# A change to a kernel

A Trainium2 kernel in Tile. Each change is traced through the code before it is run; then its result is given, and at the end why.

## The inputs

From the reference program:

~~~python
D_MODEL = 1024
BATCH = 1
SEQ = 1024
DEPTH = 1
DEC_BATCH = 1
DEC_SEQ = 256
PAST_LEN = 128
D_PLE = 256
D_CONV = D_MODEL // 2
D_RWKV = D_MODEL // 2
HEAD_SIZE = 64
N_HEADS = D_RWKV // HEAD_SIZE
LORA_W = 64
LORA_A = 64
LORA_G = 128
D_FF = 11 * D_MODEL // 4
NORM_EPS = 1e-6
GN_EPS = HEAD_SIZE * 1e-5
IN_SIZES = (D_CONV, D_CONV, D_CONV, D_RWKV, D_RWKV, D_RWKV,
            LORA_W + LORA_A, LORA_W + LORA_A, LORA_G, D_MODEL, D_MODEL)
IN_COLS = sum(IN_SIZES)
kernel_name = 'hybrid_bidir_conv_rwkv7_encoder'
_drawn_inputs = setup_inputs
def setup_inputs(seed: int = 0) -> dict:
    key = jax.random.key(seed)
    ks = iter(jax.random.split(key, 48))
    L = DEPTH
    def nrm(shape, scale):
        return scale * jax.random.normal(next(ks), shape, jnp.float32)
    def gain(shape):
        return 1.0 + nrm(shape, 0.05)
    return {
        'x_prompt': nrm((BATCH, SEQ, D_MODEL), 1.0),
        'x_sample': nrm((DEC_BATCH, DEC_SEQ, D_MODEL), 1.0),
        'p_prompt': nrm((DEPTH, BATCH, SEQ, D_PLE), 1.0),
        'p_sample': nrm((DEPTH, DEC_BATCH, DEC_SEQ, D_PLE), 1.0),
        'norm_mix_pre': gain((L, D_MODEL)),
        'norm_mix_post': gain((L, D_MODEL)),
        'norm_ffn_pre': gain((L, D_MODEL)),
        'norm_ffn_post': gain((L, D_MODEL)),
        'norm_ple_post': gain((L, D_MODEL)),
        'w_in': nrm((L, D_MODEL, IN_COLS), D_MODEL ** -0.5),
        'conv_w': nrm((L, 3, D_CONV), 3 ** -0.5),
        'conv_b': nrm((L, D_CONV), 0.02),
        'w_branch_a': nrm((L, D_CONV, D_MODEL), D_CONV ** -0.5),
        'shift_mu': jax.random.uniform(next(ks), (L, 2, LORA_W + LORA_A), jnp.float32, 0.2, 0.8),
        'decay_w0': -3.0 + nrm((L, 2, D_RWKV), 1.5),
        'decay_w2': nrm((L, 2, LORA_W, D_RWKV), 0.1),
        'iclr_a0': nrm((L, 2, D_RWKV), 0.5),
        'iclr_a2': nrm((L, 2, LORA_A, D_RWKV), LORA_A ** -0.5),
        'gate_g2': nrm((L, LORA_G, D_RWKV), LORA_G ** -0.5),
        'k_k': 0.85 + nrm((L, D_RWKV), 0.05),
        'k_a': 1.0 + nrm((L, D_RWKV), 0.05),
        'r_k': nrm((L, N_HEADS, HEAD_SIZE), 0.1),
        'gn_w': gain((L, D_RWKV)),
        'gn_b': nrm((L, D_RWKV), 0.02),
        'w_branch_b': nrm((L, D_RWKV, D_MODEL), D_RWKV ** -0.5),
        'w_out': nrm((L, D_MODEL, D_MODEL), D_MODEL ** -0.5),
        'w_up': nrm((L, D_MODEL, 2 * D_FF), D_MODEL ** -0.5),
        'ffn_conv_w': nrm((L, 3, 2 * D_FF), 3 ** -0.5),
        'ffn_conv_b': nrm((L, 2 * D_FF), 0.02),
        'w_down': nrm((L, D_FF, D_MODEL), D_FF ** -0.5),
        'w_ple': nrm((L, D_PLE, D_MODEL), D_PLE ** -0.5),
        'w_ple_gate': nrm((L, D_MODEL, D_MODEL), D_MODEL ** -0.5),
    }
def setup_inputs(seed=0):
    import zlib
    import numpy as np
    out = dict(_drawn_inputs(seed))
    spreads = {}
    factors = {'conv_b': 4.466,
     'decay_w2': 3.699,
     'k_k': 3.633,
     'k_a': 3.395,
     'gn_w': 3.322,
     'gn_b': 8.0,
     'ffn_conv_b': 3.845}
    for name, (base, spread) in spreads.items():
        noise = np.random.default_rng([zlib.crc32(name.encode()), seed]).standard_normal(out[name].shape)
        drawn = base * np.exp(spread * noise) if base else spread * noise
        out[name] = __import__('jax').numpy.asarray(drawn.astype(out[name].dtype))
    for name, factor in factors.items():
        out[name] = (out[name] * factor).astype(out[name].dtype)
    return out
~~~

## The kernel

This version passes the check below. Parts that the changes do not touch are left out, as marked.

~~~python
import numpy as np
import concourse.bass as bass
import concourse.tile as tile
from concourse import mybir
F32 = mybir.dt.float32
F32R = mybir.dt.float32r
AF = mybir.ActivationFunctionType
ALU = mybir.AluOpType
PSUM = bass.MemoryType.PSUM
DRAM = bass.MemoryType.DRAM
D = 1024
T = 1280
# ... lines 13 to 54 left out
    def sb(self, pool, shape, dt=F32, tag=None, bufs=None):
        kw = {} if bufs is None else dict(bufs=bufs)
        return pool.tile(shape, dt, name=tag, tag=tag, **kw)
# ... lines 58 to 101 left out
def build(tc, I, O, dbg=None, upto=99):
    b = B(tc, I, O)
    nc = tc.nc
    sb = b.sb
# ... lines 106 to 192 left out
    class Block:
# ... lines 194 to 197 left out
        def load(self, _):
            self.raw = sb(wp, [128, 8, 128], F32, "raw", 2)
            SP.dma_start(self.raw, w_in(self.off).rearrange("(k p) m -> p k m", p=128))
        def split(self, _):
            self.w = sb(wp, [128, 8, 128], F32R, "wh", 2), sb(wp, [128, 8, 128], F32R, "wl", 2)
            A.copy(self.w[0], self.raw)
            yield
            self.low.tensor_tensor(self.w[1], self.raw, self.w[0].bitcast(F32), ALU.subtract)
        def units(self):
# ... lines 207 to 209 left out
            for (t0, n), po in zip(TTS, PADS):
                ps = sb(pmm, [128, 512], F32, "mm")[:, 0:n]
                for k in range(8):
                    mm3(ps, (hi[:, k, :], lo[:, k, :]), ucm(t0, n)(k), k, 7)
                    yield n / 512 * 0.65
# ... lines 215 to 217 left out
    class Pair:
# ... lines 219 to 225 left out
        def units(self):
            for x in self.blocks:
                x.begin()
            for p, q in ((0, 0), (1, 0), (0, 1), (0, 2), (1, 1), (1, 2)):
                x, (t0, n), po = self.blocks[p], TTS[q], PADS[q]
                ps = sb(pmm, [128, 512], F32, "mm")[:, 0:n]
                for k in range(8):
                    mm3(ps, (x.w[0][:, k, :], x.w[1][:, k, :]), ucm(t0, n)(k), k, 7)
                    yield n / 512 * 0.65
# ... lines 235 to 237 left out
    class VBlock:
# ... lines 239 to 248 left out
        def split(self, p):
            if p in (0, 3):
                hi, lo = sb(wp, [128, 4, 256], F32R, "wh", 2), sb(wp, [128, 4, 256], F32R, "wl", 2)
            elif p == 1:
                hi, lo = sb(wk, [128, 4, 256], F32R, "vh"), sb(wk, [128, 4, 256], F32R, "vl")
# ... lines 254 to 256 left out
            yield
            V.tensor_tensor(lo, self.raw[p], hi.bitcast(F32), ALU.subtract)
            self.w.append((hi, lo))
        def units(self):
            n = 0
            for par, i2 in [(0, 0), (0, 1), (0, 2), (1, 0), (0, 3), (0, 4)] + [(1, i2) for i2 in range(1, 5)]:
                ps = sb(pmm, [128, 2, 256], F32, "mm")
                for j in range(2):
                    tk = slice((2 * i2 + j) * 128, (2 * i2 + j + 1) * 128)
                    for k in range(8):
# ... lines 267 to 271 left out
                        yield 0.33
# ... lines 273 to 275 left out
    class Fill:
# ... lines 277 to 288 left out
        def split_next(self):
            if self.ns < len(self.q):
                x, p = self.q[self.ns]
                yield from x.split(p)
                self.ns += 1
                self.load_next()
        def unit(self):
            if self.cur is None:
# ... lines 297 to 299 left out
                self.todo = [self.split_next() for _ in range(goal - max(self.planned, self.ns))]
                self.planned = goal
                self.n = 0
            t = next(self.cur, None)
# ... lines 304 to 314 left out
        def prepare(self):
            if next(self.todo[0], self) is self:
# ... lines 317 to 334 left out
    def z_block(d):
# ... lines 336 to 341 left out
        def done():
# ... lines 343 to 346 left out
            for (s0, n), (po, _) in zip(SEQS, SEQP):
# ... lines 348 to 548 left out
    class Branch:
# ... lines 550 to 552 left out
        def load(self, _):
            self.raw = sb(wp, [128, 4, 128], F32, "raw", 2)
            SP.dma_start(self.raw, I[("w_branch_a", "w_branch_b")[self.which]][0, :, self.j * 128:(self.j + 1) * 128].rearrange("(k p) m -> p k m", p=128))
        def split(self, _):
            self.w = sb(wp, [128, 4, 128], F32R, "wh", 2), sb(wp, [128, 4, 128], F32R, "wl", 2)
            A.copy(self.w[0], self.raw)
            yield
# ... lines 560 to 566 left out
        def units(self):
            (hi, lo), th, j = self.w, self.th, self.j
            for q, (t0, n) in enumerate(TTS):
                xh, xl = br[self.which][q]
                ps = sb(pmm, [128, 512], F32, "mm")[:, 0:n]
                for k in range(4):
                    mm3(ps, (hi[:, k, :], lo[:, k, :]), (xh[:, k, :], xl[:, k, :]), k, 3)
                    yield n / 512 * 0.65
# ... lines 575 to 589 left out
    class Out:
# ... lines 591 to 597 left out
        def split(self, p):
# ... lines 599 to 603 left out
            yield
            V.tensor_tensor(lo, self.raw[p], hi.bitcast(F32), ALU.subtract)
        def units(self):
            for i in self.tiles:
                for h in ((self.h,) if self.parts else (0, 1)):
                    yield from half_out(i, h)
                    t = turns[i][h] if i in turns else None
                    if t is not None:
                        yield from to_u2(t)
    HALF = 3
    turns = {4: (None, 0), 5: (1, None), 6: (2, 3), 8: (4, 5), 9: (6, 7)}
    def half_out(i, h):
# ... lines 616 to 619 left out
        for k in range(8):
            hi, lo = br["wo", h, k // 4]
            mm3(ps, (MG[q][:, k, 0, tk], MG[q][:, k, 1, tk]), (hi[:, k % 4, :], lo[:, k % 4, :]), k, 7)
            yield 0.65
# ... lines 624 to 664 left out
    def to_u2(i):
# ... lines 666 to 672 left out
        for j in range(2):
            ps = sb(pmm, [128, 4, 128], F32, "mm")
            for k in range(4):
                PE.transpose(ps[:, k, :], xss[i][:, (4 * j + k) * 128:(4 * j + k + 1) * 128], ident)
                yield 0.11
# ... lines 678 to 730 left out
    go = fill.run
# ... lines 732 to 778 left out
    for i in range(NT):
# ... lines 780 to 805 left out
        if i in (2, 3):
            for _ in fill.split_next():
# ... lines 808 to 823 left out
            V.tensor_tensor(S1["g2"][1], raw, S1["g2"][0].bitcast(F32), ALU.subtract)
        go((0, 0, 0, 2.6, 2.6, 2.6, 2.5, 2.6, 2.6, 2.6)[i])
    close(p0)
    p1b = pool("p1b", 1, side="right")
    cs1 = sb(p1b, [128, 1300], F32, "cs1")
    SP.dma_start(cs1, I["consts"][:, C_SCAN:C_BO])
    def mix(n, jobs):
        for us, j in jobs:
            go(us)
            j()
        fill.until(n + 1)
    fill.until(2)
    lora_load(0)
    lora_load(1)
    fill.pace = 0.6
    js = [(0.7, lambda i=i: g_out(i)) for i in range(NT)]
    for d in range(2):
        js.insert(3 + 4 * d, (0.7, lambda d=d: lora_split(d)))
    mix(2, [(3.0, run_side)] + js)
    sel = S1["sel"] = sb(p1, [128, DC], F32, "g2h")[:, 0:128]
    SP.dma_start(sel, I["consts"][:, C_BO:C_WI])
    fill.pace = 0.85
    rates = lambda d, hp: [(0.9, lambda: lora(d, hp, 0)), (2.0, lambda: lora(d, hp, 1))]
    for hp in range(4):
        if hp > 0:
            rk_prep(hp - 1)
            mix(2 + 2 * hp, rates(0, hp - 1) + [(5.5, lambda: bonus(hp - 1)), (2.5, lambda: bonus_t(hp - 1))])
        mix(3 + 2 * hp, (rates(1, hp - 1) if hp > 0 else [(2.4, run_side)])
            + [(1.2, lambda: kk_sum(hp)), (3.6, lambda: kk_norm(hp))])
    rk_prep(3)
    for us, j in rates(0, 3) + [(4.5, lambda: bonus(3)), (1.5, lambda: bonus_t(3)), (2.5, lambda: lora(1, 3, 0)), (2.6, lambda: lora(1, 3, 1))]:
        go(us)
        j()
    go(8.0)
    run_side()
    close(p1b, p1, psm, pt)
    pg = pool("pg", 4, PSUM, waits="tile")
    pa = pool("pa", 1, PSUM, waits="tile")
    wg = pool("wg", 1, side="right", waits="tile")
    wk = pool("wk", 1, side="right", waits="tile")
    for tg in ("vh", "vl"):
        sb(wk, [128, 4, 256], F32R, tg)
    sb(wk, [128, 8, 128], F32, "K", 1)
    LS = [sb(wk, [128, 3, 8, 64], F32, f"LS{i}") for i in range(4)]
    ZL = {}
    MT = [sb(wk, [128, 8, 64], F32, f"MT{i}") for i in range(2)]
    steps = [(0, g) for g in range(10)] + [(1, g) for g in (7, 6, 5, 4, 3, 2, 1, 0, 9, 8)]
    N = len(steps)
    st = {}
    vv = lambda t, g, par: t[par, g * 128:(g + 1) * 128, :].rearrange("(c t) m -> t c m", c=2)
    u4 = lambda t: t.rearrange("p (h c) t -> p h c t", c=2)
    halves = [slice(0, 64), slice(64, 128)]
    def load_k(n):
        if n < N:
            d, g = steps[n]
            st[n] = dict(K=sb(wk, [128, 8, 128], F32, "K", 1))
            (G if n == 0 else SP).dma_start(st[n]["K"].rearrange("p (h c) x -> p h (c x)", c=2), d_bk[d][:, g, :].rearrange("(h p) x -> p h x", p=128))
    def load_l(n):
        if n < N:
            d, g = steps[n]
            c, q = (d_cq[nm, d][:, g * 128:(g + 1) * 128].rearrange("(h p) x -> p h x", p=128) for nm in "cq")
            L = [LS[n % 4][:, i].rearrange("p (h c) t -> p h (c t)", c=2) for i in range(3)]
            e = G if n == 0 else SP
            for par in range(2):
                e.dma_start(L[par][halves[par]], c[halves[par]])
            e.dma_start(L[2], q)
    load_k(0)
    load_l(0)
    load_l(1)
    def load_v(n):
        if n >= N:
            return
        d, g = steps[n]
        SV = st[n]["SV"] = sb(wk, [128, 2, 2, 4, 64], F32, "SV", 2)
        if n in (0, 8, 10, 18):
            for par in range(2):
                V.memset(SV[halves[par], chunks(n)[0], par], 0.0)
        for par in range(2):
            SP.dma_start(SV[halves[1 - par], :, par].rearrange("t c h v -> t c (h v)"), vv(d_v, g, par))
    def a_gram(n, h):
# ... lines 904 to 911 stand in the diff
            SP.dma_start(S["W"], I["consts"][:, C_WI:C_N].rearrange("p (c j) -> p c j", c=8))
        K, L, Zl, AT = S["K"], LS[n % 4], ZL[n % 3], S["AT"]
        bc = lambda c: cst[:, c:c + 64].unsqueeze(1).broadcast_to((128, 4, 64))
        MS, MQ = bc(C_MS[d]), bc(C_MQ[d])
        pss = [sb(pg, [128, 4, 128], F32, "g") for par in range(2)]
        us = slice(4 * h, 4 * h + 4)
        for u in range(4):
            for par in range(2):
                rw = halves[par]
                PE.matmul(pss[par][:, u, :], K[rw, 4 * h + u, :], L[rw, par::2 - par, 4 * h + u, :], start=True, stop=True)
        cc, qc = slice(0, 64), slice(64, 128)
        for par in range(2):
            rw, ow, co, qo, ps = halves[par], halves[1 - par], par * 64, (1 - par) * 64, pss[par]
            V.tensor_tensor(AT[rw, us], ps[rw, :, cc], MS[rw], ALU.mult)
            V.tensor_tensor(L[ow, par, us], ps[ow, :, cc], MS[ow], ALU.mult)
            V.tensor_tensor(Zl[:, par, us, qo:qo + 64], ps[:, :, qc], MQ, ALU.mult)
            if h == 1:
                for hh in range(2):
# ... lines 930 to 935 stand in the diff
            for par in range(2):
                PE.transpose(pss[par][:, u, :], K[halves[par], u, :], ident[halves[par], halves[par]])
        for par in range(2):
            A.copy(Zl[:, par, :, par * 64:par * 64 + 64], pss[par])
    def load_u(n):
        Ut = st[n]["U"] = sb(wk, [128, 32, 32], F32, "U", 2)
        for r in range(4):
            SP.dma_start(Ut[r * 32:(r + 1) * 32], st[n]["dA"])
    def b_inv(n):
        d, g = steps[n]
        S = st[n]
        Ut = S["U"]
        W = S["W"]
        for i in (range(31) if d == 0 else range(31, 0, -1)):
            cs = slice(0, i // 4 + 1) if d == 0 else slice(i // 4, 8)
            js = slice(i + 1, 32) if d == 0 else slice(0, i)
            nc_, nj = cs.stop - cs.start, js.stop - js.start
            tm = sb(wk, [128, 8, 32], F32, "tm", 1)
            G.tensor_tensor(tm[:, cs, js], W[:, cs, i:i + 1].broadcast_to((128, nc_, nj)),
                            Ut[:, i:i + 1, js].broadcast_to((128, nc_, nj)), ALU.mult)
            G.tensor_tensor(W[:, cs, js], W[:, cs, js], tm[:, cs, js], ALU.add)
    def quads(d):
        b1, b2 = (0, 1) if d == 0 else (1, 0)
        c1, c2 = slice(b1 * 32, b1 * 32 + 32), slice(b2 * 32, b2 * 32 + 32)
        r1 = [slice(par * 64 + b1 * 32, par * 64 + b1 * 32 + 32) for par in range(2)]
        r2 = [slice(par * 64 + b2 * 32, par * 64 + b2 * 32 + 32) for par in range(2)]
        return c1, c2, r1, r2
    def b_out(n):
        W = st[n]["W"]
        dW = st[n]["dW"] = dr.tile([32, 32, 32], F32, name="dW", tag="dW", bufs=2)
        for r in range(4):
            SP.dma_start(dW.rearrange("u (c r) j -> r u c j", r=4)[r], W[r * 32:(r + 1) * 32])
    def b_back(n):
        d, g = steps[n]
        Mt, dW = MT[n % 2], st[n]["dW"]
        c1, c2, r1, r2 = quads(d)
        if n in (0, 1, 10, 11):
            for par in range(2):
                V.memset(Mt[r2[par], :, c1], 0.0)
        for par in range(2):
            for h in range(2):
                q = par * 2 + h
                SP.dma_start(Mt[q * 32:q * 32 + 32, :, h * 32:h * 32 + 32], dW[q * 8:q * 8 + 8].rearrange("u s j -> s u j"))
    def b_d(n):
        d, g = steps[n]
        c1, c2, r1, r2 = quads(d)
        Dm = st[n]["D"] = sb(wk, [128, 8, 32], F32, "Dm", 1)
        for par in range(2):
            V.transpose(Dm[r1[par]], MT[n % 2][r1[par], :, c1])
    def b_x2(n):
        d, g = steps[n]
        S = st[n]
        c1, c2, r1, r2 = quads(d)
        ps = sb(pg, [128, 4, 128], F32, "g")[:, 0:2, :].rearrange("p a (b j) -> p (a b) j", j=32)
        X2 = S["X2"] = sb(wk, [128, 8, 32], F32, "X2", 1)
        for u in range(8):
            for par in range(2):
                PE.matmul(ps[r2[par], u, :], S["AT"][r1[par], u, c2], S["D"][r1[par], u, :], start=True, stop=True)
        for par in range(2):
            A.copy(X2[r2[par]], ps[r2[par]])
    def b_m21(n):
        d, g = steps[n]
        S, Mt = st[n], MT[n % 2]
        c1, c2, r1, r2 = quads(d)
        ps = sb(pg, [128, 4, 128], F32, "g")[:, 0:2, :].rearrange("p a (b j) -> p (a b) j", j=32)
        for u in range(8):
            for par in range(2):
                PE.matmul(ps[r1[par], u, :], S["X2"][r2[par], u, :], Mt[r2[par], u, c2], start=True, stop=True)
        for par in range(2):
            A.copy(Mt[r1[par], :, c2], ps[r1[par]])
    def chunks(n):
        return (0, 1) if steps[n][0] == 0 else (1, 0)
    def c_p1(n, ci):
        S, c = st[n], chunks(n)[ci]
        SV, L = S["SV"], LS[n % 4]
        ps1 = sb(pa, [128, 4, 64], F32, "p1")
        for hp in range(4):
            for par in range(2):
                rw = halves[par]
                PE.matmul(ps1[rw, hp, :], L[:, par, 2 * hp + c, :], SV[:, c, par, hp, :], start=True, stop=True)
        R = S["R"] = sb(wk, [128, 4, 64], F32, "R", 1)
        A.copy(R, ps1)
    def c_keep(n, ci):
        S, c = st[n], chunks(n)[ci]
        Sc = S["Sc"] = sb(wk, [128, 4, 64], F32, "Sc", 1)
        for par in range(2):
            A.copy(Sc[halves[par]], S["SV"][halves[par], c, par])
    def c_sa(n, ci):
        S, c = st[n], chunks(n)[ci]
        SV, Mt, L = S["SV"], MT[n % 2], LS[n % 4]
        ps2 = sb(pa, [128, 4, 64], F32, "p1")
        psy = S["psy"] = sb(pa, [128, 4, 64], F32, "y")
        for hp in range(4):
            for par in range(2):
                rw, ow = halves[par], halves[1 - par]
                PE.matmul(psy[ow, hp, :], L[rw, 2, 2 * hp + c, :], SV[rw, c, par, hp, :], start=hp == 0, stop=False, skip_group_check=True)
            for par in range(2):
                rw = halves[par]
                PE.matmul(ps2[rw, hp, :], Mt[rw, 2 * hp + c, :], S["R"][rw, hp, :], start=True, stop=True)
        for par in range(2):
            A.copy(SV[halves[par], c, par], ps2[halves[par]])
    def c_z(n, ci):
        d, g = steps[n]
        S, order = st[n], chunks(n)
        c = order[ci]
        SV, Zl, Sc, psy = S["SV"], ZL[n % 3], S["Sc"], S["psy"]
        P = pend[:, d, :, 2 * g + c].unsqueeze(2)
        if not (ci == 1 and n in (7, 9, 17, 19)):
            ps3 = sb(pa, [128, 4, 64], F32, "p1")
            nSV, nc_ = (SV, order[1]) if ci == 0 else (st[n + 1]["SV"], chunks(n + 1)[0])
            for hp in range(4):
                for par in range(2):
                    rw, co = halves[par], par * 64
                    PE.matmul(ps3[rw, hp, :], Zl[:, par, 2 * hp + c, co:co + 64], SV[:, c, par, hp, :], start=True, stop=True)
            V.tensor_tensor(Sc, ps3, Sc, ALU.add)
            for par in range(2):
                rw = halves[par]
                V.tensor_tensor(nSV[rw, nc_, par], Sc[rw], P[rw].broadcast_to((64, 4, 64)), ALU.mult)
        for hp in range(4):
            for par in range(2):
                ow, qo = halves[1 - par], (1 - par) * 64
                PE.matmul(psy[ow, hp, :], Zl[:, par, 2 * hp + c, qo:qo + 64], SV[:, c, par, hp, :], start=False, stop=hp == 3, skip_group_check=True)
        if ci == 0:
            S["Y"] = sb(wk, [128, 2, 4, 64], F32, "Y", 1)
        A.copy(S["Y"][:, c], psy)
        if ci == 1:
            for par in range(2):
                SP.dma_start(vv(d_y[d], g, par), S["Y"][halves[1 - par]].rearrange("t c h v -> t c (h v)"))
    gnw, gnb = sb(wg, [128, DC], F32, "gnw"), sb(wg, [128, DC], F32, "gnb")
    for t, nm in ((gnw, "gn_w"), (gnb, "gn_b")):
        for par in range(2):
            SP.dma_start(t[:, par * 256:(par + 1) * 256].rearrange("p (h v) -> p h v", v=64),
                         I[nm][0].rearrange("(h p v) -> p h v", p=2, v=64)[par].unsqueeze(0).broadcast_to((128, 4, 64)))
    gts = []
    def gn_load(g, which):
        if not gts:
            for tg in ("cvp", "cvy"):
                t = sb(wq, [128, 2, DC], F32, tg)
                gts.extend((t[:, 0], t[:, 1]))
        tk = slice(g * 128, (g + 1) * 128)
        for i in which:
            SP.dma_start(gts[i].rearrange("t (q m) -> t q m", q=2), (d_y[0], d_y[1], d_v, d_g)[i][:, tk, :].rearrange("q t m -> t q m"))
        return gts
    def group_norm(g, t4):
        tk = slice(g * 128, (g + 1) * 128)
        y, y2, v, q = t4
        h8 = lambda t: t.rearrange("p (h v) -> p h v", v=64)
        bc = lambda t: t.unsqueeze(2).broadcast_to((128, 8, 64))
        V.tensor_tensor(y, y, y2, ALU.add)
        yield
        mean = sb(wg, [128, 8], F32, "gm", 2)
        V.tensor_reduce(mean, h8(y), mybir.AxisListType.X, ALU.add)
# ... lines 1088 to 1094 stand in the diff
        var = sb(wg, [128, 8], F32, "gv", 2)
        V.tensor_reduce(var, h8(y2), mybir.AxisListType.X, ALU.add)
        V.tensor_scalar(var, var, 1.0 / 64, 64e-5, ALU.mult, ALU.add)
        yield
        s = sb(wg, [128, 8], F32, "grs")
        A.activation(s, var, AF.Sqrt)
        yield
        rs = b.newton(wg, var, s, 8, "gr", V)
        yield
        V.tensor_tensor(h8(y), h8(y), bc(rs), ALU.mult)
        yield
        V.tensor_tensor(y, y, gnw, ALU.mult)
        yield
        V.tensor_tensor(y, y, gnb, ALU.add)
        yield
        V.tensor_tensor(h8(v), h8(v), bc(bon[:, g, :]), ALU.mult)
        yield
        V.tensor_tensor(y, y, v, ALU.add)
        yield
# ... lines 1114 to 1134 stand in the diff
    load_v(0)
    load_v(1)
    b_out(0)
    b_back(0)
    go(18.0)
    b_d(0)
    go(2.0)
    gn = iter(())
    def gap(us, g=0):
        k = max(1, round(us / 0.8))
        for _ in range(k):
            fill.run(us * share / k)
            if g:
                next(gn, None)
    for n in range(N):
        share = max(0.0, fill.left - TAIL) / (N - n) / 18.6
        nx, nx2 = n + 1 < N, n + 2 < N
        run_side()
# ... lines 1153 to 1181 stand in the diff
        gap(1.0, 1)
        c_sa(n, 1)
        if nx:
            b_back(n + 1)
        gap(1.5, 1)
        c_z(n, 1)
# ... lines 1188 to 1197 stand in the diff
            gl_g = steps[n][1]
            gl_t = gn_load(gl_g, (0, 1, 3))
    gn_load(gl_g, (2,))
    close(wk, pa, pg)
    pt = pool("pt3", 4, PSUM)
    ab = pool("ab", 1, side="right")
    pair = lambda nm, n: (sb(ab, [128, 4, n], F32R, nm + "h"), sb(ab, [128, 4, n], F32R, nm + "l"))
    br[0] = [pair(f"yc{q}", n) for q, (t0, n) in enumerate(TTS)]
    br[1] = [pair(f"ob{q}", n) for q, (t0, n) in enumerate(TTS)]
    def stage_yc(i):
        yc = sb(ab, [128, T], F32, "aj", 3)
        SP.dma_start(yc, d_yc[i * 128:(i + 1) * 128, :])
        fs = []
        for q, (t0, n) in enumerate(TTS):
            fs += [lambda q=q, t0=t0, n=n: A.copy(br[0][q][0][:, i, :], yc[:, t0:t0 + n]),
                   lambda q=q, t0=t0, n=n: V.tensor_tensor(br[0][q][1][:, i, :], yc[:, t0:t0 + n], br[0][q][0][:, i, :].bitcast(F32), ALU.subtract)]
        return fs
    def rest(gen):
        return [lambda: next(gen, None) for _ in range(14)]
    ycs = [stage_yc(i) for i in range(3)]
    go(4.0)
    fill.pace = 0.3
    side(ycs[0] + [lambda: ycs.append(stage_yc(3))] + ycs[1] + [lambda: load_ob(0, 2)] + ycs[2] + [lambda: load_ob(2, 2)])
    side([lambda i=i: ycs[3][i]() for i in range(6)] + rest(group_norm(gl_g, gl_t)) + [lambda: load_ob(4, 4)])
    obs = {}
    def load_ob(i, n):
        while n > 0:
            if i < 4 or i == 6:
                o = sb(ab, [128, T], F32, "aj", 3) if i < 4 else sb(wq, [128, T], F32, "cvp")
                w, ts = 2, (o[:, 0:512], o[:, 512:1024])
            else:
                w, ts = 1, (sb(wq, [128, DC], F32, "gth", 2) if i > 7 else sb(wg, [128, DC], F32, ("gnw", "gnb")[i % 2]),)
            for j, t in enumerate(ts):
                SP.dma_start(t, d_ob[(i + j) * 128:(i + j + 1) * 128, :])
                obs[i + j] = t
            i, n = i + w, n - w
    def stage_ob(i):
        q = min(i // 4, 2)
        tk = slice(i * 128 - TTS[q][0], (i + 1) * 128 - TTS[q][0])
        ps = sb(pt, [128, 4, 128], F32, "tp")
        for k in range(4):
            PE.transpose(ps[:, k, :], obs[i][:, k * 128:(k + 1) * 128], ident)
        hi, lo = (t[:, :, tk] for t in br[1][q])
        A.copy(hi, ps)
        V.tensor_tensor(lo, ps, hi.bitcast(F32), ALU.subtract)
    fill.until(first_branch)
    run_side()
    fill.pace = 0.6
    close(up)
    gp = pool("gp", 1, side="left")
    fcol = sb(gp, [128, 176], F32, "fcol")
    MGb = sb(gp, [128, 8, 2, 256], F32R, "MGb")
    ga, gb = pool("ga", 1, side="left"), pool("gb", 1, side="left")
    MG += [sb(ga, [128, 8, 2, 512], F32R, "MG0"), sb(gb, [128, 8, 2, 512], F32R, "MG1"), MGb]
    br["i", 0, 0].gate()
    load_ob(8, 2)
    br["i", 1, 0].gate()
    go(4.0)
    for i in range(NT):
        stage_ob(i)
        if i == 1:
            br["i", 0, 1].gate()
        if i == 3:
            br["i", 0, 2].gate()
        if i == 7:
            br["i", 1, 1].gate()
        go(0.9)
    fill.until(first_out - 4)
    gpost, gffn = sb(ab, [128, D], F32, "yc2h"), sb(ab, [128, D], F32, "yc2l")
    fill.until(first_out - 1)
    SP.dma_start(gpost, I["norm_mix_post"].broadcast_to((128, D)))
    SP.dma_start(gffn, I["norm_ffn_pre"].broadcast_to((128, D)))
    fill.until(first_out)
    close(pt)
    pm4 = pool("pm4", 6, PSUM)
    for i in range(2):
        load_res(i)
    fill.until(len(items) - 4)
    NK = FF // 128
    NG = NK // 2
    visits = [(kb, (j,)) for j in range(2) for kb in range(N0)] + [(kb, (0, 1)) for kb in range(N0, NK - 2)]
    visits += [(kb, (j,)) for j in range(2) for kb in (NK - 2, NK - 1)]
    ks_ = [kb for kb, js in visits if 1 in js]
    NV, NP = len(visits), 2 * N0
    TILES = (slice(0, 4), slice(4, 10))
    raws, S3, combs, blocks, unread = {}, {}, {}, {}, {}
    def raw_pool(v):
        return (gr, "raw2") if v > 1 and v % 2 == 0 else (wp, "raw")
    def load_up(v):
        if v < NV:
            raws[v] = []
            for vb in range(2):
                c = (visits[v][0] + vb * NK) * 128
                src = I["w_up"][0, :, c:c + 128].rearrange("(k p) m -> p k m", p=128)
                if v == 2 and vb == 0:
                    raws[v].append(S2)
                    continue
                pl, tg = raw_pool(v)
                r = sb(pl, [128, 8, 128], F32, tg, 2)
                SP.dma_start(r, src)
                raws[v].append(r)
    def left(g, between=lambda: None):
# ... lines 1300 to 1352 left out
    def plain(v, run):
# ... lines 1354 to 1357 left out
        for i in range(2):
# ... lines 1359 to 1368 left out
            for h in range(2):
                ps = sb(pm5, [128, 512], F32, *(("X", 4), ("Y", 2))[h])[:, 0:n]
                for kh in range(2):
# ... lines 1372 to 1377 left out
                    yield i, h, kh
# ... lines 1379 to 1382 left out
    def visit(v, between):
# ... lines 1384 to 1386 left out
        for q in range(7):
# ... lines 1388 to 1412 left out
            yield q
# ... lines 1414 to 1472 left out
    S2 = [sb(u5, [128, 4, 128], F32, "S3", 2) for _ in range(2)]
# ... lines 1474 to 1482 left out
    first = lambda: run_side(next(late))
    for v in range(N0):
        for at in plain(v, one if v else first):
            if (v, at) in ((0, (0, 1, 1)), (1, (0, 0, 1))):
                for _ in to_u2(8 + v):
# ... lines 1488 to 1526 left out
    for v in range(NP, NV):
        for q in visit(v, (lambda: run_side(next(spread))) if v == NV - 4 else two):
# ... lines 1529 to 1741 left out
def kernel(**inputs):
# ... lines 1743 to 1758 left out
    return tuple(r.results[0][f"out_{name}"] for name, _ in _OUTS)
~~~

## The check

Each version is built for the chip and then run in the instruction-level simulator with its race detector on. The run must end, and the outputs must be finite and agree with the reference within bounds. A version can fail by a data race, a semaphore race, a deadlock, NaN or inf, wrong values, a read of memory that it has not written, or a refusal by the build. The simulator fills memory that was never written with NaN and refuses most reads of bytes that still belong to an earlier tile. Tile gives a tile its slot at its first write; tiles of one tag take their slots in the order in which the code first writes them, while other ready work may be reordered; a deadlock over slots is found when the kernel is built.

## Change 1, to the kernel above

~~~diff
--- before.py
+++ after.py
@@ -904,8 +904,6 @@
         d, g = steps[n]
         S = st[n]
         if h == 0:
-            if n < 3:
-                ZL[n] = sb(wk, [128, 2, 8, 128], F32, f"ZL{n}")
             S["AT"] = sb(wk, [128, 8, 64], F32, "AT", 3)
             S["dA"] = dr.tile([32, 32, 32], F32, name="dA", tag="dA", bufs=2)
             S["W"] = sb(wk, [128, 8, 32], F32, "W", 2)
@@ -930,6 +928,8 @@
                     q = par * 2 + hh
                     SP.dma_start(S["dA"][q * 8:q * 8 + 8].rearrange("u s t -> s u t"), AT[q * 32:q * 32 + 32, :, hh * 32:hh * 32 + 32])
     def a_t(n):
+        if n < 3:
+            ZL[n] = sb(wk, [128, 2, 8, 128], F32, f"ZL{n}")
         K, Zl = st[n]["K"], ZL[n % 3]
         pss = [sb(pg, [128, 8, 64], F32, "g") for par in range(2)]
         for u in range(8):
@@ -1088,7 +1088,8 @@
         V.tensor_scalar(mean, mean, 1.0 / 64, None, ALU.mult)
         yield
         V.tensor_tensor(h8(y), h8(y), bc(mean), ALU.subtract)
-        yield
+        for _ in range(3):
+            yield
         A.activation(y2, y, AF.Square)
         yield
         yield
@@ -1114,21 +1115,21 @@
         pq = lambda t: t.rearrange("t (p h v) -> t p h v", p=2, v=64)
         V.tensor_tensor(v.rearrange("t (h p v) -> t p h v", p=2, v=64), pq(y), pq(q), ALU.mult)
         SP.dma_start(d_ob[tk, :], v)
-    go(9.0)
+    go(12.6)
+    a_t(0)
     for h in range(2):
         a_gram(0, h)
         go(1.2)
     load_u(0)
     b_inv(0)
-    a_t(0)
     load_k(1)
     load_l(2)
-    go(14.0)
+    go(10.4)
+    a_t(1)
     for h in range(2):
         a_gram(1, h)
         go(1.2)
     load_u(1)
-    a_t(1)
     load_k(2)
     b_inv(1)
     go(8.0)
@@ -1153,29 +1154,32 @@
         load_l(n + 3)
         b_x2(n)
         c_p1(n, 0)
-        gap(1.3)
         if n >= 11:
             gn = group_norm(gl_g, gl_t)
+        if nx2:
+            a_t(n + 2)
+        else:
+            gap(0.8)
         b_m21(n)
         c_keep(n, 0)
         if nx2:
             a_gram(n + 2, 0)
-        gap(0.6)
+        else:
+            gap(1.0)
         c_sa(n, 0)
         if nx2:
             a_gram(n + 2, 1)
-        gap(1.0)
+        else:
+            gap(1.0)
         c_z(n, 0)
         if nx2:
             load_u(n + 2)
             b_inv(n + 2)
         if n >= 11:
             gn_load(gl_g, (2,))
-        gap(2.4, 1)
+        gap(3.2, 1)
         c_p1(n, 1)
         c_keep(n, 1)
-        if nx2:
-            a_t(n + 2)
         load_k(n + 3)
         if nx:
             b_out(n + 1)
@@ -1188,10 +1192,10 @@
         fill.until(v_block + 1)
         if nx2:
             load_v(n + 2)
-        gap(4.9, 1)
+        gap(5.5, 1)
         if nx:
             b_d(n + 1)
-        gap(5.9, 1)
+        gap(7.4, 1)
         for _ in gn:
             pass
         if n >= 10:
~~~

### Trace

1. The diff, hunk by hunk.
- `a_gram`: the first creation of `ZL[n]` for n < 3 goes away (SBUF pool `wk`, tags `ZL0`..`ZL2`).
- `a_t`: the same creation is added at its top.
- `group_norm`: one `yield` after the mean subtraction becomes three.
- Prelude: `a_t(0)` and `a_t(1)` move ahead of `a_gram(0, h)` and `a_gram(1, h)`; `go` values become 12.6 and 10.4.
- Step loop, first half: `a_t(n + 2)` moves from after `c_keep(n, 1)` to before `b_m21(n)`; gaps change or become `else` branches. PSUM tag `g` (4 slots) is taken in a new order.
- Step loop, second half: gaps become 3.2, 5.5 and 7.4.

2. Names and `ZL`. `a_t(n)` reads `st[n]["K"]`, set by `load_k(n)`, and `ZL[n % 3]`, which it creates for n = 0, 1, 2. `a_gram(n, h)` binds `Zl` from `ZL[n % 3]`, and every `a_gram(n, ...)` now follows `a_t(n)`: 0 and 1 in the prelude, 2 in step 0. The names are bound before use. `a_t` does not need `AT`, `dA` or `W`, which `a_gram(n, 0)` still makes.

3. Does the early `a_t(n + 2)` overwrite a live `ZL`? In step n it writes index (n + 2) % 3. Step 1 writes `ZL[0]` for block 3; its last reader is `c_z(0, 1)` in step 0, earlier in the code. Step 17 writes `ZL[1]` for block 19; its last reader is `c_z(16, 1)`. Step n itself reads n % 3, and the next block is (n + 1) % 3. The write waits for an earlier read through tracked tile dependencies. No conflict.

4. Are all parts of `Zl` written? `A.copy(Zl[:, par, :, par * 64:par * 64 + 64], pss[par])` fills 0:64 for par 0 and 64:128 for par 1. `a_gram` fills `qo:qo + 64` with qo = (1 - par) * 64, the other halves. The two are disjoint, so swapping them changes no value.

5. `K` has one slot. `load_k(1)` comes after `a_t(0)` and both `a_gram(0, h)`; `load_k(2)` after `a_t(1)` and `a_gram(1, h)`; in step n `load_k(n + 3)` comes after `a_t(n + 2)` and both grams. In the prelude `a_t(1)` follows `load_k(1)`. Every slot is freed by readers that stand earlier.

6. PSUM `g`, four slots of one 2 KiB bank each. Order in step n: `b_x2` 1, `a_t` 2, `b_m21` 1, gram half 0 2, gram half 1 2. The fifth tile, the first of gram half 0, reuses the `b_x2` bank, evacuated by `A.copy(X2[r2[par]], ps[r2[par]])`; the next reuses an `a_t` bank, evacuated by `A.copy(Zl...)`. Those copies need nothing later in the code: X2's only slot was released by `b_m21(n - 1)`, and the `ZL` readers are in step n - 1. No slot cycle shows.

7. `AT` (3 slots), `W` and `U` (2): block n + 2 takes `AT` when block n - 1's last reader `b_x2(n - 1)` is past; `W` of block n was last read by `b_out(n)` in step n - 1. The positions of these first writes relative to their readers have not changed.

8. Gaps. With `nx2` the sum was 1.3 + 0.6 + 1.0 + 2.4 + 1.0 + 1.5 + 4.9 + 5.9 = 18.6, and is now 3.2 + 1.0 + 1.5 + 5.5 + 7.4 = 18.6. In steps 18 and 19 it is 2.8 more, so slightly more filler is used there. The prelude total stays 23.0. `share` only paces filler, and `fill.until(v_block + 1)` remains. The `fill` body is left out, so exact landing points are not judged.

9. `gn` within the loop. For n >= 11 `gn = group_norm(gl_g, gl_t)` is created, `gn_load(gl_g, (2,))` stands before the first `gap(3.2, 1)`, and the generator is drained by `for _ in gn: pass`. Whatever the number of yields, the in-loop uses finish, at n = 11 as at n = 19. The loop at n = 19 then sets `gl_g = steps[19][1]`, which is 8.

10. Is there a use of `group_norm` that is not drained? After the loop: `rest(group_norm(gl_g, gl_t))`, with `return [lambda: next(gen, None) for _ in range(14)]`. That is exactly 14 advances, and no other reference to the generator is held in the printed lines.

11. Yields before the change: after `y + y2` 1, after the mean 2, after the subtraction 3, after `Square` 4 and 5, after `var` 6, after `Sqrt` 7, after `newton` 8, after `rs` 9, `gnw` 10, `gnb` 11, `bon` 12, `y + v` 13. Thirteen yields, so the 14th `next` runs the tail: the multiplication by `q` and `SP.dma_start(d_ob[tk, :], v)`. The constant 14 matches the old generator exactly.

12. Yields after the change: the subtraction has 3, 4, 5; `Square` 6, 7; `var` 8; `Sqrt` 9; `newton` 10; `rs` 11; `gnw` 12; `gnb` 13; `bon` 14; `y + v` 15. Sixteen advances are needed. The 14th stops right after `V.tensor_tensor(h8(v), h8(v), bc(bon[:, g, :]), ALU.mult)`. So `V.tensor_tensor(y, y, v, ALU.add)`, the gate product and the store to `d_ob` are never emitted for g = 8.

13. Who reads those rows? `load_ob(8, 2)` takes the branch for i > 7: `SP.dma_start(t, d_ob[(i + j) * 128:(i + j + 1) * 128, :])`, rows 1024 to 1151. The only printed store to `d_ob` is that in `group_norm`, and block 8 is visited last in direction 1, so g = 8 was normalised only by this truncated call. `stage_ob(8)` then transposes `obs[8]` into `br[1][2]`, which feeds `Branch.units` for the last 256 tokens.

14. What is in those rows? The declaration of `d_ob` is left out, but nothing printed writes these rows earlier. Memory never written is NaN. The NaN arises on every schedule, since the instructions are simply absent.

15. Weighing. The reordering of `a_t` holds: slots, names and values close. The certain fault is the two extra yields against the fixed count of 14, which drops the last store to `d_ob`. No dependency is left unsatisfied by the absent store, so the build should go through and the run should proceed until the loaded rows show NaN. A report as a read of unwritten memory is the neighbouring reading, and finite wrong values would need `d_ob` to lie on older data. The forecast is a failure with NaN.

Verdict before the run: it produces NaN or inf (chance of passing: 4 in 100).

### Result

The version produced NaN or inf.

~~~text
NonfiniteError: d_ob_67 has 65536 nan elements, 100%
~~~

## Trying a fix

Step 12 found it: the message's 65536 elements of `d_ob_67`, 100% NaN, equal the 128 by 512 rows of g = 8 whose store is never emitted. `rest` must supply 16 advances; that keeps the new spacing. The loop's other use drains itself.

~~~diff
--- before.py
+++ after.py
@@ -1218,5 +1218,5 @@
         return fs
     def rest(gen):
-        return [lambda: next(gen, None) for _ in range(14)]
+        return [lambda: next(gen, None) for _ in range(16)]
     ycs = [stage_yc(i) for i in range(3)]
     go(4.0)
~~~

Fifteen yields plus the tail need 16 advances, so the store of g = 8 is emitted again, before `load_ob(4, 4)` takes the slots of `gnw`, `gnb` and `cvp`. Two more side jobs shift that load slightly; the body of `side` is left out, though `run_side()` follows before the first `stage_ob`. A fault that the NaN hid later in the run remains possible, but the slot order was already accepted by the build. Chance of passing: 90 in 100.

The patched version passed the check.

The pass confirms that 16 advances run the generator to its end, so the patch cures the fault; the patched version was not run on a chip. It gives up no part of the change, since the spacing after the subtraction stays. The count in `rest` is still kept by hand, so the next added `yield` breaks it again. The remark on the shift of `load_ob(4, 4)` rests on the left-out body of `side`.

## Why change 1 failed

A generator that yields N times needs N + 1 advances to run the code behind its last `yield`. That rule is Python's own; the counts come from the code. Before the change, the 13 yields of `group_norm` matched `range(14)` in `rest` exactly, with no advance to spare.

On a chip (not run) the store would be equally absent, so the rows would lack their normalised values.

The trace in hindsight. The forecast was right, and steps 10 to 12 decided it. A recount gives the same yields and the same gap sum of 18.6. The 23.0 that step 8 calls the prelude total is the sum of the two changed `go` values only.

Step 14 rested partly on left-out lines (the declaration of `d_ob`); the message's full NaN count settles that doubt. The pass of the patched version also shows that the moved `a_t` meets no race in the simulator and no deadlock over slots in the build.

To carry over. When a change adds or removes a `yield` in a generator that emits instructions, find each consumer and check any that advances it a fixed number of times: N yields need N + 1 advances before the tail, here the only store, is emitted.
